# A change to a kernel

A Trainium2 kernel in raw Bass. Each change is traced through the code before it is run; then its result is given, and at the end why.

## The inputs

From the reference program:

~~~python
D_MODEL = 1024
BATCH = 1
SEQ = 1024
DEPTH = 1
DEC_BATCH = 8
DEC_SEQ = 1
PAST_LEN = 1024
PAGE_SIZE = 128
HEAD_DIM = 64
H_FOX = 6
H_SB = 6
FOX_W = H_FOX * HEAD_DIM
SB_W = H_SB * HEAD_DIM
D_LRU = D_MODEL - FOX_W - SB_W
LRU_BLOCKS = 4
LRU_BW = D_LRU // LRU_BLOCKS
LRU_C = 8.0
LRU_CONV = 4
D_FF = 2816
FFN_CONV = 3
Q_BLOCK = 128
DN_ALPHA = (2 * DEPTH) ** 0.25
DN_BETA = (8 * DEPTH) ** -0.25
LN_EPS = 1e-5
FGATE_BIAS = 3.0
IN_SIZES = (FOX_W, FOX_W, FOX_W, H_FOX, SB_W, SB_W, SB_W, D_LRU, D_LRU)
IN_SCALES = (1.0, 1.0, DN_BETA, 1.0, 1.0, 1.0, DN_BETA, 1.0, 1.0)
IN_SPLITS = tuple(int(v) for v in np.cumsum(IN_SIZES)[:-1])
kernel_name = "hybrid_fox_sb_rglru_step"
~~~

The reference program's inputs, by name, type and shape:

~~~text
x_prompt: float32 [1, 1024, 1024]
x_sample: float32 [8, 1, 1024]
cache_fox_k: float32 [1, 80, 128, 6, 64]
cache_fox_v: float32 [1, 80, 128, 6, 64]
cache_fox_logf: float32 [1, 80, 128, 6]
cache_sb_k: float32 [1, 80, 128, 6, 64]
cache_sb_v: float32 [1, 80, 128, 6, 64]
state_lru_h: float32 [1, 8, 256]
state_lru_conv: float32 [1, 8, 3, 256]
state_ffn_conv: float32 [1, 8, 2, 2816]
page_table: int32 [8, 8]
c_prompt: float32 [1, 1024]
c_sample: float32 [8, 1024]
w_ada: float32 [1, 1024, 6144]
b_ada: float32 [1, 6144]
w_in: float32 [1, 1024, 2822]
b_fgate: float32 [1, 6]
w_lru_conv: float32 [1, 4, 256]
b_lru_conv: float32 [1, 256]
w_rgate: float32 [1, 4, 64, 64]
b_rgate: float32 [1, 256]
w_igate: float32 [1, 4, 64, 64]
b_igate: float32 [1, 256]
lru_lambda: float32 [1, 256]
w_out: float32 [1, 1024, 1024]
ln1_g: float32 [1, 1024]
ln1_b: float32 [1, 1024]
w_up: float32 [1, 1024, 5632]
w_ffn_conv: float32 [1, 3, 2816]
b_ffn_conv: float32 [1, 2816]
w_down: float32 [1, 2816, 1024]
ln2_g: float32 [1, 1024]
ln2_b: float32 [1, 1024]
~~~

## The kernel

This version passes the check below. Parts that the changes do not touch are left out, as marked.

~~~python
import concourse.bass as bass
from concourse import mybir
from concourse.alu_op_type import AluOpType as ALU
from contextlib import ExitStack
F32 = mybir.dt.float32
F32R = mybir.dt.float32r
I32 = mybir.dt.int32
ACT = mybir.ActivationFunctionType
AX = mybir.AxisListType
ds = bass.ds
P = 128
def hybrid_step(nc, i, o):
    SEQ, D = i["x_prompt"].shape[1:]
    NB = i["x_sample"].shape[0]
# ... lines 15 to 17 left out
    KT = D // P
    TT = SEQ // P
    HD = i["cache_fox_k"].shape[4]
    H = i["cache_fox_k"].shape[3]
    W = H * HD
    WT = W // P
    DL = i["state_lru_h"].shape[2]
    LT = DL // P
    DFF = i["w_down"].shape[1]
    FT = DFF // P
    NPG = i["page_table"].shape[1]
    NPOOL = i["cache_fox_k"].shape[1]
    NC = NB + 1
# ... lines 31 to 34 left out
    assert CH * NCH == TOK and CH % 2 == 0
    w_in = i["w_in"][0].rearrange("(k p) n -> p k n", p=P)
    w_ada = i["w_ada"][0].rearrange("(k p) n -> p k n", p=P)
    with ExitStack() as ctx:
        def sb(name, shape, dt=F32):
            return ctx.enter_context(nc.sbuf_tensor(name, shape, dt))
        def sem(name):
            return ctx.enter_context(nc.semaphore(name))
        def sems(name, n):
            return [sem(f"{name}{k}") for k in range(n)]
        f_scr = nc.dram_tensor("f_scr", [2, H, SEQ], F32).ap()
        sq_scr = nc.dram_tensor("sq_scr", [NB, 2 * W], F32).ap()
        ps = ctx.enter_context(nc.psum_tensor("ps", [P, 8, 512], F32))
        psA, psB, psT = ps[:, 0:3], ps[:, 3:6], ps[:, 6:8]
        proj_ps = (psA, psB)
# ... lines 50 to 58 stand in the diff
        NVB = 4 * FT
        NVC = NB * 3 * LT + NB * LT
        NVD = NB * 2 * FT
        vecT = sb("vecT", [P, NVA + NVB + NVC + NVD])
        w_raw = sb("w_raw", [P, 4, KT, P])
        w_hi = sb("w_hi", [P, 2, KT, P], F32R)
        w_lo = sb("w_lo", [P, 2, KT, P], F32R)
        misc = sb("misc", [P, TOK])
        ada_rows = misc[:, 0:1024].rearrange("c (a n) -> c a n", a=2)
        ones = sb("ones", [P, 1])
        sel = sb("sel", [P, NC])
        ln_st = sb("ln_st", [P, 2, 16])
        stA = ExitStack()
        def sbA(name, shape, dt=F32):
            return stA.enter_context(nc.sbuf_tensor(name, shape, dt))
        table = sbA("table", [1, NB * NPG], I32)
# ... lines 75 to 77 left out
        stV = ExitStack()
        vec_rows = stV.enter_context(nc.sbuf_tensor("vec_rows", [P, 6, P], F32))
        cT = stV.enter_context(nc.sbuf_tensor("cT", [P, KT, 32], F32))
        stV.close()
# ... lines 82 to 86 left out
        st = ExitStack()
        x_rows = st.enter_context(nc.sbuf_tensor("x_rows", [P, TT, D], F32))
        st.close()
        st7 = ExitStack()
        def sb7(name, shape, dt=F32):
            return st7.enter_context(nc.sbuf_tensor(name, shape, dt))
        r_t = sb7("r_t", [P, LT, TOK])
# ... lines 94 to 120 left out
        xs_rows = xrT[0:NB, 1, 0:D]
        h_full = xgT[:, :, 0:512]
# ... lines 123 to 125 left out
        w_ada1 = st8a.enter_context(nc.sbuf_tensor("w_ada1", [P, 2, KT, 512], F32))
# ... lines 127 to 156 left out
        at = (WT + 1) * R48
# ... lines 158 to 172 left out
        A_SLH = A_SLC + NB * 3 * LT
        A_SFC = NVA + NVB + NVC
        resT = sb("resT", [P, KT, TOK])
        st8 = ExitStack()
        def sb8(name, shape, dt=F32):
            return st8.enter_context(nc.sbuf_tensor(name, shape, dt))
        wo_hi = sb8("wo_hi", [P, KT - 2, KT, P], F32R)
        wo_lo = sb8("wo_lo", [P, KT - 2, KT, P], F32R)
        x_hat = sb8("x_hat", [P, 3, D])
        xs_hat = sb8("xs_hat", [NB, 2, D])
# ... lines 183 to 186 left out
        st8.close()
        GMAX = 6
        GROUPS = []
        while sum(GROUPS) < FT:
            left = -(-(FT - sum(GROUPS)) // GMAX)
            GROUPS.append(-(-(FT - sum(GROUPS)) // left))
        st9 = ExitStack()
        def sb9(name, shape, dt=F32):
            return st9.enter_context(nc.sbuf_tensor(name, shape, dt))
# ... lines 196 to 199 left out
        u_g = sb9("u_g", [P, TOK])
        ffn_cols = sb9("ffn_cols", [P, FT, 2 + NB])
        g_tmp = sb9("g_tmp", [P, NB])
        ffn_2 = sb9("ffn_2", [2 + NB, 2, 8, P])
        st9.close()
        ln2g, ln2b = u_a[:, 0:D], u_c[:, 0:D]
        ffn_rows = (ffn_2[:, 0], ffn_2[:, 1], misc[0:2 + NB, 0:8 * P].rearrange("r (f p) -> r f p", p=P))
        y_tile = (u_g[:, 0:D], w_raw[:, 2].rearrange("p k n -> p (k n)"), w_raw[:, 3].rearrange("p k n -> p (k n)"))
# ... lines 208 to 221 stand in the diff
        s_aev = sem("s_aev")
        s_one = sem("s_one")
        s_xt = sem("s_xt")
        s_hf = sem("s_hf")
        s_hhi = sem("s_hhi")
        s_hlo = sem("s_hlo")
        s_hs = sem("s_hs")
        s_wl = sems("s_wl", 2)
        s_whi = sem("s_whi")
        s_wlo = sem("s_wlo")
        s_pm = sem("s_pm")
# ... lines 233 to 237 left out
        s_kl = sems("s_kl", 2)
        s_ql = sems("s_ql", 2)
# ... lines 240 to 244 left out
        s_tab = sem("s_tab")
# ... lines 246 to 255 left out
        s_vl = sems("s_vl", 2 * NPG)
        d_v = sem("d_v")
        d_ac = sem("d_ac")
        g_wl = sems("g_wl", 2)
# ... lines 260 to 262 left out
        g_ev = sems("g_ev", 2)
        o_pm = sem("o_pm")
        o_ev = sem("o_ev")
        n_x = sems("n_x", 2)
# ... lines 267 to 287 left out
        y_s = sems("y_s", 3)
# ... lines 289 to 322 left out
        PRE = NCH * PHASES[0]
# ... lines 324 to 349 left out
        def halves(u):
            t, qb, c = UNITS[u]
            if qb < 4:
                at = 2 * qb % 8
                return at, at + 1
            at = (8 + 4 * (qb - 4)) % 8
# ... lines 356 to 362 left out
        at = PRE
# ... lines 364 to 378 left out
        order = [("k", 0)]
# ... lines 380 to 396 left out
        def dense_bank(u):
            return (psA[:, 2], psB[:, 2])[u % 2] if u < PRE else ps_dense
        def score_bank(u):
            return ps[:, u % 2 * 2:u % 2 * 2 + 2]
        ADA_AFTER = {1: 0, 3: 1, 5: 2, 7: 3, 9: 4, 11: 5, 13: 6, 14: 7}
# ... lines 402 to 404 left out
        R_CONV = 7 * LT + 1
        R_LOGA = R_CONV + 4 + LT
        R_ONE = R_LOGA + 3
        R_COLS = R_ONE + 2 + LT + 2 + 1
# ... lines 409 to 413 left out
        def y_bank(n):
            return (psT[:, 0:2], psB[:, 1:3])[n % 2]
        SPANS = [(0, 3 * P), (5 * P, TOK), (3 * P, 5 * P)]
        TILES = [(0, 1, 2), (5, 6, 7, TT), (3, 4)]
        ORDER = [tt for tiles in TILES for tt in tiles]
        AT = {tt: n for n, tt in enumerate(ORDER)}
        SAMPLED = 1
        D_AT = 3 * KT
        H2_AT = [(), (), (), (), (), (0, 1, 2), (3, 4, 5), (6, 7)]
        def tok_cols(tt):
            return slice(tt * P, tt * P + P) if tt < TT else slice(SEQ, TOK)
        def mm_bank(m):
            return (psA, psB)[m % 2][:, 0]
# ... lines 427 to 434 stand in the diff
        pools = (i["cache_fox_k"][0].rearrange("n t h d -> n t (h d)"),
                 i["cache_sb_k"][0].rearrange("n t h d -> n t (h d)"))
        ALPHA = 2.0 ** 0.25
        EPS = 1e-5
        NF = [sum(GROUPS[:k]) for k in range(len(GROUPS) + 1)]
        G_UP0 = [KT + 2 * NF[k] + KT * k for k in range(len(GROUPS))]
        G_DN0 = [KT + 2 * NF[k + 1] + KT * k for k in range(len(GROUPS))]
# ... lines 442 to 445 left out
        xs_rows_d = i["x_sample"].rearrange("b t d -> (b t) d")
        vpools = (i["cache_fox_v"][0].rearrange("n t h d -> n t (h d)"),
                  i["cache_sb_v"][0].rearrange("n t h d -> n t (h d)"))
        y_rows_d = o["y_prompt"][0].rearrange("(t p) d -> p t d", p=P)
        def v_pages(engine, b, kind):
            for p in range(NPG):
                page = engine.value_load(table[0:1, ds(b * NPG + p, 1)], min_val=0, max_val=NPOOL - 1)
                engine.wait_ge(d_v, 2 * NPG * b + NPG * kind + p + 1)
# ... lines 454 to 503 stand in the diff
                ada_load(ADA1 + 2 + k, k % 2, ADA1 + 1 + k)
                if n:
                    w_load(n)
            sp.dma_start(bfg[:], i["b_fgate"].rearrange("a h -> h a")).then_inc(s_c, 16)
            def f_load(t):
                for par in range(2):
                    r0 = 64 * par + 32 * (t % 2)
                    src = f_scr[:, 2 * t + par]
                    sp.dma_start(f_rq[r0:r0 + 2].bitcast(F32), src).then_inc(s_fl, 16)
                    sp.dma_start(f_rk[r0 + 2:r0 + 4].bitcast(F32), src).then_inc(s_fl, 16)
# ... lines 514 to 521 left out
            sp.dma_start(o["p_fox_logf"][0, 0].rearrange("(t p) h -> p t h", p=P), lg_out[:, 0:TT]).then_inc(s_lo_, 16)
            sp.dma_start(o["s_fox_logf"][0, :, 0], lg_out[0:NB, TT]).then_inc(s_lo_, 16)
            sp.wait_ge(s_tab, 16)
            def pages(b, kind, j):
                r = NB * kind + b
                sp.wait_ge(s_km, 2 * r + 2)
                row = sq_scr[ds(b, 1), kind * W:kind * W + W].to_broadcast([P, W])
                sp.dma_start(q_row[:, j], row).then_inc(s_ql[j], 16)
                for half in range(2):
                    sp.wait_ge(s_kfree, 2 * r + half + 1)
                    for x in range(NPG // 2):
                        p = NPG // 2 * half + x
                        page = sp.value_load(table[0:1, ds(b * NPG + p, 1)], min_val=0, max_val=NPOOL - 1)
                        if kind == 0:
                            sp.dma_start(lf_pages[:, p, ds(b, 1), :].rearrange("p a h -> p (a h)"),
                                         i["cache_fox_logf"][0][ds(page, 1)].rearrange("a t h -> (a t) h")).then_inc(s_lf, 16)
                        sp.dma_start(k_page[:, half, x], pools[kind][ds(page, 1)].rearrange("a t w -> (a t) w")).then_inc(s_kl[half], 16)
# ... lines 539 to 549 left out
            sp.dma_start(o["s_lru_conv"][0, :, 0:2], i["state_lru_conv"][0, :, 1:3]).then_inc(s_cc, 16)
            sp.dma_start(o["s_ffn_conv"][0, :, 0:1], i["state_ffn_conv"][0, :, 1:2]).then_inc(s_cc, 16)
            def g_load(m, slot, src, nk=KT):
                sp.wait_ge(g_ws, m + 1)
                sp.dma_start(w_raw[:, slot, 0:nk], src).then_inc(g_wl[slot], 16)
            sp.wait_ge(s_wlo, NIN)
# ... lines 556 to 589 left out
            sp.wait_ge(u_l, FT)
            sp.dma_start(ln2g[:], i["ln2_g"].to_broadcast([P, D])).then_inc(y_b, 16)
            sp.dma_start(ln2b[:], i["ln2_b"].to_broadcast([P, D])).then_inc(y_b, 16)
            for c in range(3):
                nf = min(8, FT - 8 * c)
                sp.wait_ge(y_f, 2 * c + 2)
                src, cols = ffn_rows[c][:, 0:nf], slice(8 * c * P, (8 * c + nf) * P)
                sp.dma_start(o["p_ffn_conv"][0, 0, :, cols].rearrange("r (f p) -> r f p", p=P), src[0:2]).then_inc(y_fs, 16)
                sp.dma_start(o["s_ffn_conv"][0, :, 1, cols].rearrange("r (f p) -> r f p", p=P), src[2:2 + NB]).then_inc(y_fs, 16)
# ... lines 599 to 613 left out
        def _(pool):
            nc.gpsimd.memset(ident[:], 0.0).then_inc(s_idz, 1)
# ... lines 616 to 654 left out
            for n, tt in enumerate(ORDER):
                rows = P if tt < TT else NB
                pool.wait_ge(y_g, n + 1)
                nc.gpsimd.tensor_tensor(y_tile[n % 3][0:rows], y_tile[n % 3][0:rows], ln2b[0:rows], ALU.add).then_inc(y_o, 1)
        @block.vector
        def _(dve):
# ... lines 661 to 664 left out
            nc.vector.scalar_tensor_tensor(out=c_rows, in0=c_rows, scalar=1.0, in1=c_half,
                                           op0=ALU.add, op1=ALU.mult).then_inc(s_csil, 1)
            dve.wait_ge(s_const, 2)
            for half in range(2):
                for e in range(2):
                    rows, full = slice(64 * half, 64 * half + 64), slice(64 * e, 64 * e + 64)
                    nc.vector.tensor_copy(sel2[rows, e], ident[full])
                    nc.vector.tensor_copy(mk[rows, :, e], mask_f[full])
            dve.wait_ge(s_vt, 1)
            nc.vector.tensor_reduce(sel[:], ident[:].rearrange("p (j c) -> p c j", c=32)[:, 0:NC], AX.X, ALU.add)
            nc.vector.memset(cT[:, :, NC:32], 0.0)
            nc.vector.tensor_copy(cT[:, :, 0:NC], psT[:, 0, 0:KT * NC].rearrange("p (k c) -> p k c", c=NC)).then_inc(s_vte, 1)
            dve.wait_ge(s_vt, 2)
            nc.vector.tensor_copy(vecT[:, 0:NVA + NVB + NVC], psT[:, 1, 0:NVA + NVB + NVC]).then_inc(s_vte, 1)
            nc.vector.tensor_copy(vecT[:, A_SFC:A_SFC + NVD], psT[:, 0, 0:NVD]).then_inc(s_vte, 1)
            dve.wait_ge(s_vte, 3)
            def mod_evict(n, chunk, bank):
                dve.wait_ge(s_atr, n + 1)
# ... lines 683 to 692 stand in the diff
                dve.wait_ge(s_wl[slot], 16 * (n // 2 + 1))
                if n >= 2:
                    dve.wait_ge(s_pm, NCH * (n - 1))
                V.tensor_copy(w_hi[:, slot, :, 0:cols], w_raw[:, slot, :, 0:cols]).then_inc(s_whi, 1)
# ... lines 697 to 714 stand in the diff
            dve.wait_ge(s_hs, 2)
            nc.vector.tensor_copy(acts_hi[:, :, SEQ:TOK], hs_full[:]).then_inc(s_hs, 1)
            dve.wait_ge(s_hs, 3)
            nc.vector.tensor_tensor(acts_lo[:, :, SEQ:TOK], hs_full[:], acts_hi[:, :, SEQ:TOK].bitcast(F32), ALU.subtract).then_inc(s_hs, 1)
            def reduce(r):
                kind, b, half = r // (2 * NB), r // 2 % NB, r % 2
                dve.wait_ge(s_km, r + 5)
                V.tensor_reduce(scores[:, kind, NPG // 2 * half:NPG // 2 * half + NPG // 2, b],
                                k_page[:, half].rearrange("p a (h d) -> p a h d", d=HD), AX.X, ALU.add).then_inc(s_kfree, 1)
            def step(ins):
                ins.then_inc(s_fc, 1)
            def gates_logit():
                dve.wait_ge(s_c, 48)
                dve.wait_ge(s_pe, NCH * 4)
                step(V.tensor_scalar(lgT, lgT, bfg[:, 0:1], -1.0, ALU.add, ALU.mult))
                dve.wait_ge(s_fc, 1)
                step(V.tensor_scalar(fg_e, lgT, BIG, None, ALU.min))
            def gates_sum():
# ... lines 733 to 738 left out
                step(V.tensor_tensor_scan(fcum, ones[0:H].to_broadcast([H, SEQ]), lgT[:, 0:SEQ], 0.0, ALU.mult, ALU.add))
# ... lines 740 to 743 left out
            def mod_more(k):
                mod_evict(ADA1 + k, ADA1 + k, psT[:, 1, 0:4 * NC])
# ... lines 746 to 761 left out
            dve.wait_ge(s_aev, ADA_N)
            V.tensor_scalar(modT[:, 4 * KT:5 * KT], modT[:, 4 * KT:5 * KT], 1.0, None, ALU.add).then_inc(s_one, 1)
            dve.wait_ge(s_fp, 1)
            V.tensor_copy(lg_out[:, 0:TT], ps_val[:, 0:TT * H].rearrange("p (t h) -> p t h", h=H))
            V.tensor_copy(lg_out[0:NB, TT], ps_val[0:NB, TT * H:TT * H + H]).then_inc(s_fp, 1)
# ... lines 767 to 811 left out
            dve.wait_ge(s_pm, NCH * NIN)
# ... lines 813 to 894 left out
            def v_units(t):
                for i4 in range(NB // 2):
                    for kind in range(2):
# ... lines 898 to 901 left out
                        V.scalar_tensor_tensor(out=d_acc[:, kind], in0=V_BANKS[2 * i4 + kind][0:R48, 0:W], scalar=d_grp[:, b:b + 1],
                                               in1=d_acc[:, kind], op0=ALU.mult, op1=ALU.add).then_inc(d_ac, 1)
# ... lines 904 to 930 left out
            def split_into(m, slot, round_, hi, lo, nk=KT):
                dve.wait_ge(g_wl[slot], 16 * round_)
                V.tensor_copy(hi, w_raw[:, slot, 0:nk]).then_inc(g_wh, 1)
                dve.wait_ge(g_wh, m + 1)
                V.tensor_tensor(lo, w_raw[:, slot, 0:nk], hi.bitcast(F32), ALU.subtract).then_inc(g_ws, 1)
# ... lines 936 to 963 left out
            V.tensor_tensor(ln_f[:, 1], ln_f[:, 1], modT[:, 3 * KT:4 * KT, 0], ALU.add).then_inc(n_k, 1)
            def norm_rows(n, rows, src, sem_, sq, inc0):
# ... lines 966 to 972 left out
                V.tensor_scalar(st[:, 14:15], st[:, 13:14], EPS, None, ALU.add).then_inc(sem_, 1)
# ... lines 974 to 982 left out
            def sample_gates():
                dve.wait_ge(o_ev, (SAMPLED + 1) * KT)
                V.tensor_tensor(resT[:, :, SEQ:TOK], resT[:, :, SEQ:TOK], modT[:, 2 * KT:3 * KT, 1:NC], ALU.mult).then_inc(n_s, 1)
            def norm_tile(n, tt):
                if tt < TT:
                    dve.wait_ge(n_x[n % 2], 16 * (sum(1 for x in ORDER[:n] if x < TT and AT[x] % 2 == n % 2) + 1))
# ... lines 989 to 993 left out
                src = y_bank(n)[0:rows].rearrange("p a n -> p (a n)")
                V.scalar_tensor_tensor(out=x, in0=x, scalar=ALPHA, in1=src, op0=ALU.mult, op1=ALU.add).then_inc(n_r, 1)
# ... lines 996 to 998 left out
                if tt < TT:
                    dst, c = x_hat[:, tt - SPANS[[c for c in range(3) if tt in TILES[c]][0]][0] // P], [c for c in range(3) if tt in TILES[c]][0]
                    if c:
                        dve.wait_ge(n_b, KT * c)
                else:
                    dst = xs_hat[:, 1]
                V.tensor_scalar(dst, x, st[:, 12:13], st[:, 15:16], ALU.subtract, ALU.mult).then_inc(n_r, 1)
# ... lines 1006 to 1023 left out
            V.tensor_tensor(hs2[:, 0], hs2[:, 0], over_b(vecT[:, A_L1B:A_L1B + KT]), ALU.add).then_inc(n_s, 1)
            dve.wait_ge(n_s, 1 + 2)
            V.tensor_scalar(resT[:, :, SEQ:TOK], hs2[:, 0], ALPHA, None, ALU.mult)
            V.tensor_tensor(hs2[:, 1], hs2[:, 0], modT[:, k1, 1:NC], ALU.mult).then_inc(n_s, 1)
            dve.wait_ge(n_s, 1 + 3)
            V.tensor_tensor(hs2[:, 1], hs2[:, 1], modT[:, 3 * KT:4 * KT, 1:NC], ALU.add).then_inc(n_s, 1)
# ... lines 1030 to 1034 left out
            sfc = vecT[:, A_SFC:A_SFC + NVD].rearrange("p (b k f) -> p b k f", k=2, f=FT)
            def wc(n, F):
                return vecT[:, ds(A_WFC + n * FT + F, 1)]
            def conv(k, F):
                dve.wait_ge(g_ev[0], KT // 2 * (k + 1) + F + 2)
                V.tensor_scalar(u_c[:], u_a[:], wc(2, F), vecT[:, ds(A_BFC + F, 1)], ALU.mult, ALU.add).then_inc(u_d, 1)
                dve.wait_ge(u_d, 3 * F + 1)
                for n in (1, 0):
                    d = 2 - n
                    V.scalar_tensor_tensor(out=u_c[:, d:SEQ], in0=u_a[:, 0:SEQ - d], scalar=wc(n, F), in1=u_c[:, d:SEQ], op0=ALU.mult, op1=ALU.add)
                    V.scalar_tensor_tensor(out=u_c[:, SEQ:TOK], in0=sfc[:, :, n, ds(F, 1)].rearrange("p b a -> p (b a)"), scalar=wc(n, F),
                                           in1=u_c[:, SEQ:TOK], op0=ALU.mult, op1=ALU.add).then_inc(u_d, 1)
                    if n == 1:
                        dve.wait_ge(u_d, 3 * F + 2)
            def gated(k, f, F):
                dve.wait_ge(u_g_, F + 1)
                dve.wait_ge(g_pm, G_UP0[k] + 2 * f + 4)
                V.tensor_tensor(u_g[:].rearrange("p (c n) -> p c n", c=NCH), u_g[:].rearrange("p (c n) -> p c n", c=NCH),
                                psB[:, :, 0:CH], ALU.mult).then_inc(g_ev[1], 1)
                dve.wait_ge(g_ev[1], KT // 2 * (k + 1) + F + 2)
                V.tensor_copy(g_hi[:, ds(f, 1)], u_g[:].rearrange("p (a n) -> p a n", a=1)).then_inc(u_h, 1)
                dve.wait_ge(u_h, F + 1)
                V.tensor_tensor(g_lo[:, ds(f, 1)], u_g[:].rearrange("p (a n) -> p a n", a=1), g_hi[:, ds(f, 1)].bitcast(F32), ALU.subtract).then_inc(u_l, 1)
# ... lines 1058 to 1066 left out
            def down(k, t, last):
                for j in range(2):
# ... lines 1069 to 1083 left out
                    V.tensor_tensor(acc[:, SEQ:TOK], acc[:, SEQ:TOK], g_tmp[:], ALU.add).then_inc(u_s, 1)
# ... lines 1085 to 1100 left out
            def down_add(c, m):
# ... lines 1102 to 1107 left out
                if c == SAMPLED:
                    V.tensor_tensor(g_tmp[:], mm_bank(m)[:, SEQ - a:TOK - a], modT[:, 5 * KT + m, 1:NC], ALU.mult).then_inc(o_ev, 1)
                    dve.wait_ge(o_ev, D_AT + n + 1)
                    V.tensor_tensor(resT[:, m, SEQ:TOK], resT[:, m, SEQ:TOK], g_tmp[:], ALU.add).then_inc(u_s, 1)
# ... lines 1112 to 1114 left out
            def norm2(n):
                rows = P if ORDER[n] < TT else NB
# ... lines 1117 to 1121 left out
            def scale2(n):
                rows = P if ORDER[n] < TT else NB
# ... lines 1124 to 1134 left out
            for c in range(1, 4):
                at = [AT[tt] for tt in TILES[c - 1]]
                for m in range(KT):
                    if c < 3:
                        down_add(c, m)
                        n = (m - 1) // 2
                        if m % 2 == 1 and n < len(at):
                            norm2(at[n])
                            if n >= 1:
                                scale2(at[n - 1])
                    elif m < len(at):
                        norm2(at[m])
                        if m >= 1:
                            scale2(at[m - 1])
# ... lines 1149 to 1154 stand in the diff
                act.wait_ge(s_amm, n + 1)
# ... lines 1156 to 1172 stand in the diff
            smps = [o[k][0].rearrange("b t h d -> (b t) (h d)") for k in ("s_fox_k", "s_sb_k", "s_fox_v", "s_sb_v")]
            def evict(u):
                n, c = divmod(u, NCH)
                kind, x = IN_TILES[n]
                a, b = c * CH, min(c * CH + CH, SEQ)
                bank = dense_bank(u)
                act.wait_ge(s_pm, u + 1)
                if c == 0:
# ... lines 1181 to 1195 left out
                else:
                    if c == NCH - 1:
                        A.activation(smpT[:, smp_at(kind, x)], bank[:, b - a:CH], ACT.Copy)
                    if kind == "q":
                        last = A.activation(qT[:, x, a:b], bank[:, 0:b - a], ACT.Identity, scale=SCALE)
# ... lines 1201 to 1208 left out
            def to_tokens(kind, x):
# ... lines 1210 to 1215 left out
                slot = 1 if (kind, x) == ("k", 0) else x % 2
# ... lines 1217 to 1220 left out
                A.activation(tok[:, slot].rearrange("p (a t) n -> p a (t n)", a=2), psT, ACT.Copy).then_inc(t_e, 1)
                act.wait_ge(t_e, n + 1)
                act.dma_start(toks[kind, x // WT][:, :, x % WT * P:x % WT * P + P], tok[:, slot]).then_inc(s_so, 16)
                stored += 1
            def take_turned(u):
# ... lines 1226 to 1229 left out
                A.activation(pt[:, u % 2, :, 0:n], psT[:, :, 0:n], ACT.Copy).then_inc(t_e, 1)
# ... lines 1231 to 1237 left out
            def odds(u):
# ... lines 1239 to 1250 left out
                at = SEQ - nk + 512 * c
                A.activation(stick[:, x % 2 * 2:x % 2 * 2 + 2, at:at + n], score_bank(u)[:, :, 0:n], ACT.Sigmoid, scale=-1.0).then_inc(b_z, 1)
# ... lines 1253 to 1256 left out
            def w_load(n):
                act.wait_ge(s_wlo, n - 1)
                act.dma_start(w_raw[:, n % 2], w_in[:, :, in_col(n):in_col(n) + P]).then_inc(s_wl[n % 2], 16)
            for u in range(PRE):
# ... lines 1261 to 1264 left out
                if u == NCH * 3:
                    act.wait_ge(s_vt, 4)
                    query_rows(0, ps_val, s_te, 1)
                if u == NCH * 4 - 1:
# ... lines 1269 to 1272 left out
                    A.activation(fg_e, fg_e, ACT.Ln, bias=1.0).then_inc(s_fa, 1)
# ... lines 1274 to 1276 left out
            for g in range(NU + V_LAG):
# ... lines 1278 to 1289 left out
                if g == UP + 2:
                    act.wait_ge(f_s, UP)
                    for par in range(2):
                        src = f_scr[:, 2 * (WT - 1) + par]
                        act.dma_start(f_rq[64 * par:64 * par + 2].bitcast(F32), src).then_inc(s_fl, 16)
                        act.dma_start(f_rk[64 * par + 2:64 * par + 4].bitcast(F32), src).then_inc(s_fl, 16)
# ... lines 1296 to 1299 left out
            act.wait_ge(s_vt, 5)
            A.activation(smp_out[:].rearrange("p (t j) n -> p t (j n)", j=4), psA[0:NB], ACT.Copy).then_inc(s_te, 1)
# ... lines 1302 to 1306 left out
            A.activation(d_f[:], d_f[:], ACT.Exp, bias=d_small[:, 0:1], accum_out=d_small[:, 1:2]).then_inc(d_a, 1)
# ... lines 1308 to 1310 left out
            A.activation(d_e[:], d_e[:], ACT.Ln, bias=1.0).then_inc(d_a, 1)
# ... lines 1312 to 1316 left out
            A.activation(r_c[:, 3], r_c[:, 3], ACT.Ln, bias=1.0).then_inc(r_s, 1)
            act.wait_ge(r_d, R_CONV)
            for g in range(2):
                for t in range(LT):
                    act.wait_ge(r_p, 2 * g + t + 1)
                    A.activation((r_t, r_i)[g][:, t].rearrange("p (c n) -> p c n", c=NCH), proj_ps[t][:, :, 0:CH], ACT.Tanh,
                                 bias=r_c[:, g, t:t + 1], scale=0.5).then_inc(r_s, 1)
# ... lines 1324 to 1331 left out
            def gate_evict(c, m):
# ... lines 1333 to 1337 left out
                A.activation(resT[:, m, a:b], mm_bank(m)[:, 0:b - a], ACT.Identity, scale=modT[:, 2 * KT + m, 0:1]).then_inc(o_ev, 1)
# ... lines 1339 to 1343 left out
            def h2_evict(c, f):
# ... lines 1345 to 1351 left out
                A.activation(h2_full[:, n % 2, 0:b - a], bank, ACT.Identity, bias=ln_f[:, 1, f:f + 1], scale=ln_f[:, 0, f:f + 1]).then_inc(n_h, 1)
# ... lines 1353 to 1356 left out
            for c in range(1, 4):
                at = [AT[tt] for tt in TILES[c - 1]]
                for m in range(KT):
                    if c < 3:
                        gate_evict(c, m)
                    if 2 <= m < 2 + len(at):
                        root1(at[m - 2])
# ... lines 1364 to 1366 left out
            for k, gs in enumerate(GROUPS):
                with act.Fori(0, gs) as f:
# ... lines 1369 to 1371 left out
                    A.activation(ffn_cols[:, ds(F, 1)].rearrange("p a n -> p (a n)"), psA[:, 2, CH - NB - 2:CH], ACT.Copy)
                    A.activation(u_a[:].rearrange("p (c n) -> p c n", c=NCH), psA[:, :, 0:CH], ACT.Copy).then_inc(g_ev[0], 1)
# ... lines 1374 to 1376 left out
            for c in range(3):
                nf = min(8, FT - 8 * c)
                act.wait_ge(y_f, 2 * c + 1)
                A.activation(ffn_rows[c][:, 0:nf].rearrange("r f n -> r (f n)"), psA[0:2 + NB, 1:3].rearrange("p a n -> p (a n)")[:, 0:nf * P],
                             ACT.Copy).then_inc(y_f, 1)
            for n, tt in enumerate(ORDER):
                rows = P if tt < TT else NB
                roots(n, rows, y_d, y_q, 5 * n + 3)
                if n >= 3:
                    act.wait_ge(y_s[n % 3], 16 * (n // 3))
                act.wait_ge(y_d, 5 * n + 5)
                A.activation(y_tile[n % 3][0:rows], y_bank(n)[0:rows].rearrange("p a n -> p (a n)"), ACT.Identity,
                             bias=ln_st[0:rows, n % 2, 14:15], scale=ln_st[0:rows, n % 2, 15:16]).then_inc(y_n, 1)
        @block.tensor
        def _(pe):
            pe.wait_ge(s_ident, 1)
            pe.wait_ge(s_csil, 2)
# ... lines 1394 to 1409 stand in the diff
                    last = nc.tensor.matmul(dst[g], cT[:, k], w[:, k], start=k < 4, stop=k >= KT - 4)
                last.then_inc(s_amm, 1)
            def ada_turn(slot, dst):
# ... lines 1413 to 1444 stand in the diff
                if u >= PRE:
                    pe.wait_ge(s_pe, u)
# ... lines 1447 to 1457 stand in the diff
                ada(w_ada1[:, slot], psT[:, 0])
                pe.wait_ge(s_arow, n + 1)
                pe.wait_ge(s_aev, n)
                ada_turn(slot, psT[:, 1])
            def query_rows(kind, bank):
                for t in range(WT):
                    last = nc.tensor.transpose(bank[0:NB, t * P:(t + 1) * P], smpT[:, 2 * t + kind], ident[:])
# ... lines 1465 to 1468 left out
            def to_tokens(kind, x):
                turn_free(TURN[kind, x])
                pe.wait_ge(s_pe, NCH * (tile_no(*((kind, x) if kind != "s" else ("q", NP2 - 1))) + 1))
                if kind == "s":
                    query_rows(1, psT[:, 0]).then_inc(t_m, 1)
                    return
                src = kT[:, x % 2] if kind == "k" else vT
                for q in range(TT):
                    last = nc.tensor.transpose(psT[:, q // 4, q % 4 * P:q % 4 * P + P], src[:, q * P:(q + 1) * P], ident[:])
                last.then_inc(t_m, 1)
            def scores_of(u):
# ... lines 1480 to 1489 left out
                rows, keys = slice(qb * P, qb * P + P), slice(512 * c, 512 * c + n)
# ... lines 1491 to 1500 left out
                if diag:
                    at = qb % 4 * P
                    for e in range(2):
                        for hd in range(2):
                            r = slice(HD * hd, HD * hd + HD)
                            last = nc.tensor.matmul(bank[:, hd, at:at + P], sel2[r, e], mk[r, 0 if fox else 1, e], start=False, stop=e == 1)
                last.then_inc(f_s, 1)
            def turn(u):
# ... lines 1509 to 1511 left out
                else:
                    pe.wait_ge(b_wa, step_of(u) - WT * TT + 1)
                    pe.wait_ge(b_wb, step_of(u) - WT * TT + 1)
                turn_free(TURN["u", u])
                for hd in range(2):
                    for b in range(width(u) // P):
                        last = nc.tensor.transpose(psT[:, hd, b * P:b * P + P], pr[:, halves(u)[hd], b * P:b * P + P], ident[:])
                last.then_inc(t_m, 1)
            def values(u):
# ... lines 1521 to 1526 left out
                        pe.wait_ge(v_e, 2 * t + qb // 4)
                    else:
                        pe.wait_ge(s_fp, 2)
                for b in range(width(u) // P):
                    kb = 4 * c + b
                    for hd in range(2):
                        r = slice(HD * hd, HD * hd + HD)
# ... lines 1534 to 1553 stand in the diff
                if u == NCH * 5 - 1:
                    pe.wait_ge(s_te, 1)
                    pe.wait_ge(s_fc, 4)
                    for q in range(TT):
                        nc.tensor.transpose(ps_val[:, q * H:(q + 1) * H], lgT[:, q * P:(q + 1) * P], ident[0:H, 0:H])
                    nc.tensor.transpose(ps_val[0:NB, TT * H:TT * H + H], lgT[:, SEQ:TOK], ident[0:H, 0:H]).then_inc(s_fp, 1)
                if u == NCH * 5 + 1:
                    pe.wait_ge(s_arow, ADA_N)
                    pe.wait_ge(s_aev, ADA_N)
                    to_tokens("k", 0)
            pe.wait_ge(s_pe, PRE)
            for g in range(NU + V_LAG):
# ... lines 1566 to 1571 left out
                for u in SLOT_DENSE.get(g, ()):
                    dense(u)
# ... lines 1574 to 1576 left out
            for t in range(WT):
                for j in range(4):
                    last = nc.tensor.transpose(psA[0:NB, t, j * P:(j + 1) * P], smpT[:, 2 * WT + 4 * t + j], ident[:])
            last.then_inc(s_vt, 1)
# ... lines 1581 to 1587 left out
            for p in range(NPG):
                dst = slice(p % 4 * P, p % 4 * P + P)
# ... lines 1590 to 1596 left out
            nc.tensor.matmul(psA[0:R48, 2, 1:2], d_spread[:].rearrange("p b h -> p (b h)"), ones[0:H], start=True, stop=True).then_inc(d_t, 1)
# ... lines 1598 to 1600 left out
            nc.tensor.matmul(psA[0:NB, 2, 0:R48], d_grp[:], d_diag[:], start=True, stop=True).then_inc(d_t, 1)
# ... lines 1602 to 1606 left out
            nc.tensor.matmul(psT[0:R48, 1, 0:W], d_self[:], smp_out[:, 2:4 * WT:4], start=True, stop=True).then_inc(d_t, 1)
# ... lines 1608 to 1631 left out
            for kind in range(2):
                for v in range(WT):
                    at = (kind * WT + v) * R48
# ... lines 1635 to 1660 left out
            def to_rows(n, src):
                cols, dst = tok_cols(ORDER[n]), y_bank(n)
# ... lines 1663 to 1692 left out
            for c in range(1, 4):
                at = [AT[tt] for tt in TILES[c - 1]]
# ... lines 1695 to 1705 left out
            pe.wait_ge(n_r, 6 * (AT[TT] + 1))
# ... lines 1707 to 1727 left out
            def down_project(c, m):
# ... lines 1729 to 1731 left out
                if n < 2:
                    pe.wait_ge(g_ev[n], KT // 2 * len(GROUPS) + FT + 1)
                    pe.wait_ge(u_l, FT)
# ... lines 1735 to 1752 left out
            for c in range(1, 4):
                at = [AT[tt] for tt in TILES[c - 1]]
# ... lines 1755 to 1792 left out
~~~

## The check

Each version is built for the chip and then run in the instruction-level simulator with its race detector on. The run must end, and the outputs must be finite and agree with the reference within bounds. A version can fail by a data race, a semaphore race, a deadlock, NaN or inf, wrong values, a read of memory that it has not written, or a refusal by the build. The simulator fills memory that was never written with NaN and refuses most reads of bytes that still belong to an earlier tile. The race detector takes semaphore waits and drains, with what follows from them, as order. Queue order serves between TensorE's matmuls and transposes, except in the row-tile case below; on another engine it does not order a compute instruction's write after an earlier compute instruction's read, whatever the distance. It also counts as data races, when nothing orders them, two engines on one PSUM bank and 32-partition quadrant, reads included; two matmuls from different row tiles of one tiling mode into one bank and quadrant; and two Pool instructions in which different Q7 cores both read or both write the same 16 partitions, the cores being counted from each operand's start partition. A wait on an engine's compute instruction covers its earlier compute instructions. Most reads of SBUF or PSUM bytes last written under another tensor's name are refused, padding included.

## Change 1, to the kernel above

~~~diff
--- before.py
+++ after.py
@@ -50,9 +50,6 @@
         ps_val, ps_dense = psB[:, 1], psB[:, 2]
         ident = sb("ident", [P, P])
         acts_hi = sb("acts_hi", [P, KT, TOK], F32R)
-        st0 = ExitStack()
-        w_ada_early = st0.enter_context(nc.sbuf_tensor("w_ada_early", [P, 2, KT, 512], F32))
-        st0.close()
         acts_lo = sb("acts_lo", [P, KT, TOK], F32R)
         modT = sb("modT", [P, 6 * KT, NC])
         NVA = 6 * KT + 4 * LT + 4 * LT + 2 * KT
@@ -208,14 +205,14 @@
         wd_hi, wd_lo = acts_hi[:, :, 0:D], acts_lo[:, :, 0:D]
         s_c = sem("s_c")
         s_small = sem("s_small")
-        s_x = sems("s_x", 2)
+        s_x = sems("s_x", 3)
         s_idz = sem("s_idz")
         s_ident = sem("s_ident")
         s_csil = sem("s_csil")
         s_ctanh = sem("s_ctanh")
         s_vt = sem("s_vt")
         s_vte = sem("s_vte")
-        s_al = sems("s_al", 4)
+        s_al = sems("s_al", 2)
         s_amm = sem("s_amm")
         s_arow = sem("s_arow")
         s_atr = sem("s_atr")
@@ -427,8 +424,11 @@
         def h2_bank(n):
             return psA[:, 1 + n % 2]
         V_BANKS = [psA[:, 0], psA[:, 1], psA[:, 2], psB[:, 0], psB[:, 1], psB[:, 2], psT[:, 0], psT[:, 1]]
+        def chunk_of(n):
+            return KT // 2 * (n // KT) + n % (KT // 2), n // (KT // 2) % 2
         block = ctx.enter_context(nc.Block())
         ADA1 = 2 * KT * P // 512
+        ADA_COL = [0, 2, 1, 3, *range(4, 6 * KT * P // 512)]
         ADA_N = 6 * KT * P // 512
         assert ADA1 == 4 and ADA_N == ADA1 + 2 * WT + 2
         NSMALL = 16
@@ -454,50 +454,30 @@
                 engine.dma_start(v_page[:, kind, p], vpools[kind][ds(page, 1)].rearrange("a t w -> (a t) w")).then_inc(s_vl[NPG * kind + p], 16)
         @block.sync
         def _(sp):
-            small = 0
-            def load(dst, src):
-                nonlocal small
-                small += 16
-                sp.dma_start(dst, src).then_inc(s_small, 16)
             sp.dma_start(c_rows[0:1], i["c_prompt"]).then_inc(s_c, 16)
             sp.dma_start(c_rows[1:NC], i["c_sample"]).then_inc(s_c, 16)
             for n in range(2):
-                sp.dma_start(w_ada1[:, n], w_ada[:, :, n * 512:n * 512 + 512]).then_inc(s_al[n], 16)
-            at = 0
-            for name in ("b_ada", "w_lru_conv", "b_lru_conv", "b_rgate", "b_igate", "lru_lambda", "ln1_g", "ln1_b"):
-                src = i[name]
-                if len(src.shape) == 3:
-                    src = src.rearrange("a b c -> a (b c)")
-                src = src.rearrange("a (r p) -> (a r) p", p=P)
-                load(vec_rows[at:at + src.shape[0], 0], src)
-                at += src.shape[0]
-            load(vec_rows[0:3 * FT, 1], i["w_ffn_conv"].rearrange("a k (f p) -> (a k f) p", p=P))
-            load(vec_rows[3 * FT:4 * FT, 1], i["b_ffn_conv"].rearrange("a (f p) -> (a f) p", p=P))
-            load(vec_rows[0:NB * 3 * LT, 2], i["state_lru_conv"].rearrange("a b k (f p) -> (a b k f) p", p=P))
-            load(vec_rows[NB * 3 * LT:NVC, 2], i["state_lru_h"].rearrange("a b (f p) -> (a b f) p", p=P))
-            sfc = i["state_ffn_conv"].rearrange("a b k (f p) -> (a b k f) p", p=P)
-            for n in range(3):
-                r = min(P, NVD - n * P)
-                load(vec_rows[0:r, 3 + n], sfc[n * P:n * P + r])
-            load(xs_rows, i["x_sample"].rearrange("b t d -> (b t) d"))
-            sp.dma_start(table[:], i["page_table"].rearrange("b n -> (b n)").rearrange("(a n) -> a n", a=1)).then_inc(s_tab, 16)
-            assert small == 16 * NSMALL
-            for n in range(2, ADA1):
-                sp.dma_start(w_ada_early[:, n - 2], w_ada[:, :, n * 512:n * 512 + 512]).then_inc(s_al[n], 16)
+                sp.dma_start(w_ada1[:, n], w_ada[:, :, ADA_COL[n] * 512:ADA_COL[n] * 512 + 512]).then_inc(s_al[n], 16)
             xv = i["x_prompt"][0].rearrange("(t p) d -> p t d", p=P)
             def ada_load(n, slot, free):
                 sp.wait_ge(s_amm, free)
-                sp.dma_start(w_ada1[:, slot], w_ada[:, :, ds(n * 512, 512)]).then_inc(s_al[slot], 16)
+                sp.dma_start(w_ada1[:, slot], w_ada[:, :, ds(ADA_COL[n] * 512, 512)]).then_inc(s_al[slot], 16)
             def w_load(n):
                 if n >= 2:
                     sp.wait_ge(s_wlo, n - 1)
                 cols = H if IN_TILES[n][0] == "f" else P
                 sp.dma_start(w_raw[:, n % 2, :, 0:cols], w_in[:, :, in_col(n):in_col(n) + cols]).then_inc(s_wl[n % 2], 16)
+            sp.dma_start(x_rows[:, :, 0:D // 2], xv[:, :, 0:D // 2]).then_inc(s_x[0], 16)
+            for n in range(2, ADA1):
+                ada_load(n, n % 2, n - 1)
+            w_load(0)
             for h in range(2):
-                sp.dma_start(x_rows[:, h * TT // 2:(h + 1) * TT // 2], xv[:, h * TT // 2:(h + 1) * TT // 2]).then_inc(s_x[h], 16)
-                w_load(h)
+                t = slice(h * TT // 2, (h + 1) * TT // 2)
+                sp.dma_start(x_rows[:, t, D // 2:D], xv[:, t, D // 2:D]).then_inc(s_x[1 + h], 16)
+            w_load(1)
+            sp.dma_start(table[:], i["page_table"].rearrange("b n -> (b n)").rearrange("(a n) -> a n", a=1)).then_inc(s_tab, 16)
             for j in range(2):
-                ada_load(ADA1 + j, j, j + 1)
+                ada_load(ADA1 + j, j, ADA1 + j - 1)
             for n in (2, 3):
                 w_load(n)
             for k, n in enumerate((4, None, 5, None, 6, 7)):
@@ -683,10 +663,12 @@
                 rows = bank.rearrange("p (k c) -> p k c", c=NC)
                 nc.vector.tensor_tensor(modT[:, ds(4 * chunk, 4)], rows, vecT[:, ds(4 * chunk, 4)].rearrange("p (k c) -> p k c", c=1).to_broadcast([P, 4, NC]),
                                         ALU.add).then_inc(s_aev, 1)
-            for n in range(ADA1):
-                mod_evict(n, n, psB[:, n % 2, 0:4 * NC])
-            dve.wait_ge(s_aev, ADA1)
-            nc.vector.tensor_scalar(modT[:, KT:2 * KT], modT[:, KT:2 * KT], 1.0, None, ALU.add).then_inc(s_one, 1)
+            def mod_pair(fh):
+                for n in range(2 * fh, 2 * fh + 2):
+                    mod_evict(n, ADA_COL[n], psT[:, 1, 0:4 * NC] if fh else psB[:, n % 2, 0:4 * NC])
+                dve.wait_ge(s_aev, 2 * fh + 2)
+                k = slice(KT + KT // 2 * fh, KT + KT // 2 * (fh + 1))
+                nc.vector.tensor_scalar(modT[:, k], modT[:, k], 1.0, None, ALU.add).then_inc(s_one, 1)
             V = nc.vector
             def split(n):
                 slot, cols = n % 2, H if IN_TILES[n][0] == "f" else P
@@ -697,18 +679,19 @@
                 dve.wait_ge(s_whi, n + 1)
                 V.tensor_tensor(w_lo[:, slot, :, 0:cols], w_raw[:, slot, :, 0:cols], w_hi[:, slot, :, 0:cols].bitcast(F32),
                                 ALU.subtract).then_inc(s_wlo, 1)
-            for h in range(2):
-                if h == 1:
+            for fh in range(2):
+                if fh == 1:
                     split(0)
-                for f in range(KT):
-                    n = h * KT + f
+                mod_pair(fh)
+                for n in range(KT * fh, KT * fh + KT):
+                    f, h = chunk_of(n)
                     dve.wait_ge(s_hf, n + 1)
                     nc.vector.tensor_copy(acts_hi[:, f, h * 512:h * 512 + 512], h_full[:, n % 2]).then_inc(s_hhi, 1)
                     dve.wait_ge(s_hhi, n + 1)
                     nc.vector.tensor_tensor(acts_lo[:, f, h * 512:h * 512 + 512], h_full[:, n % 2],
                                             acts_hi[:, f, h * 512:h * 512 + 512].bitcast(F32), ALU.subtract).then_inc(s_hlo, 1)
             dve.wait_ge(s_vt, 3)
-            dve.wait_ge(s_one, 1)
+            dve.wait_ge(s_one, 2)
             nc.vector.tensor_tensor(hs_full[:], psB[:, 2, 0:KT * NB].rearrange("p (k b) -> p k b", b=NB), modT[:, KT:2 * KT, 1:NC], ALU.mult).then_inc(s_hs, 1)
             dve.wait_ge(s_hs, 1)
             nc.vector.tensor_tensor(hs_full[:], hs_full[:], modT[:, 0:KT, 1:NC], ALU.add).then_inc(s_hs, 1)
@@ -1149,6 +1132,29 @@
                 scale2(at[-1])
         @block.scalar
         def _(act):
+            small = 0
+            def load(dst, src):
+                nonlocal small
+                small += 16
+                act.dma_start(dst, src).then_inc(s_small, 16)
+            at = 0
+            for name in ("b_ada", "w_lru_conv", "b_lru_conv", "b_rgate", "b_igate", "lru_lambda", "ln1_g", "ln1_b"):
+                src = i[name]
+                if len(src.shape) == 3:
+                    src = src.rearrange("a b c -> a (b c)")
+                src = src.rearrange("a (r p) -> (a r) p", p=P)
+                load(vec_rows[at:at + src.shape[0], 0], src)
+                at += src.shape[0]
+            load(vec_rows[0:3 * FT, 1], i["w_ffn_conv"].rearrange("a k (f p) -> (a k f) p", p=P))
+            load(vec_rows[3 * FT:4 * FT, 1], i["b_ffn_conv"].rearrange("a (f p) -> (a f) p", p=P))
+            load(vec_rows[0:NB * 3 * LT, 2], i["state_lru_conv"].rearrange("a b k (f p) -> (a b k f) p", p=P))
+            load(vec_rows[NB * 3 * LT:NVC, 2], i["state_lru_h"].rearrange("a b (f p) -> (a b f) p", p=P))
+            sfc = i["state_ffn_conv"].rearrange("a b k (f p) -> (a b k f) p", p=P)
+            for n in range(3):
+                r = min(P, NVD - n * P)
+                load(vec_rows[0:r, 3 + n], sfc[n * P:n * P + r])
+            load(xs_rows, i["x_sample"].rearrange("b t d -> (b t) d"))
+            assert small == 16 * NSMALL
             act.wait_ge(s_csil, 1)
             nc.scalar.activation(c_rows, c_half, ACT.Tanh).then_inc(s_ctanh, 1)
             def mod_rows(n, slot, bank, reused=True):
@@ -1156,17 +1162,19 @@
                 if reused:
                     act.wait_ge(s_atr, n - 1)
                 nc.scalar.activation(ada_rows[:, slot], bank, ACT.Copy).then_inc(s_arow, 1)
-            for n in range(ADA1):
-                mod_rows(n, n % 2, psA[:, n % 2], reused=n >= 2)
-            act.wait_ge(s_one, 1)
-            for h in range(2):
-                for f in range(KT):
-                    n = h * KT + f
-                    act.wait_ge(s_xt, n + 1)
-                    if n >= 2:
-                        act.wait_ge(s_hlo, n - 1)
-                    nc.scalar.activation(h_full[:, n % 2], proj_ps[n % 2][:, n // 2 % 2], ACT.Identity,
-                                         bias=modT[:, f, 0:1], scale=modT[:, KT + f, 0:1]).then_inc(s_hf, 1)
+            def modulate(n):
+                f, h = chunk_of(n)
+                act.wait_ge(s_xt, n + 1)
+                if n >= 2:
+                    act.wait_ge(s_hlo, n - 1)
+                nc.scalar.activation(h_full[:, n % 2], proj_ps[n % 2][:, n // 2 % 2], ACT.Identity,
+                                     bias=modT[:, f, 0:1], scale=modT[:, KT + f, 0:1]).then_inc(s_hf, 1)
+            for fh in range(2):
+                for n in range(2 * fh, 2 * fh + 2):
+                    mod_rows(n, n % 2, psT[:, 0] if fh else psA[:, n % 2], reused=n >= 2)
+                act.wait_ge(s_one, fh + 1)
+                for n in range(KT * fh, KT * fh + KT):
+                    modulate(n)
             A = nc.scalar
             toks = {k: o[n][0].rearrange("a (t p) h d -> p (a t) (h d)", p=P)
                     for k, n in ((("k", 0), "p_fox_k"), (("k", 1), "p_sb_k"), (("v", 0), "p_fox_v"), (("v", 1), "p_sb_v"))}
@@ -1394,16 +1402,6 @@
             for k in range(KT):
                 last = nc.tensor.transpose(psT[:, 0, k * NC:(k + 1) * NC], c_rows[:, k * P:(k + 1) * P], ident[0:NC, 0:NC])
             last.then_inc(s_vt, 1)
-            pe.wait_ge(s_small, 16 * NSMALL)
-            pe.wait_ge(s_vte, 1)
-            at = 0
-            for n, r in enumerate((NVA, NVB, NVC)):
-                nc.tensor.transpose(psT[:, 1, at:at + r], vec_rows[0:r, n], ident[0:r, 0:r])
-                at += r
-            for n in range(3):
-                r = min(P, NVD - n * P)
-                last = nc.tensor.transpose(psT[:, 0, n * P:n * P + r], vec_rows[0:r, 3 + n], ident[0:r, 0:r])
-            last.then_inc(s_vt, 1)
             def ada(w, dst):
                 for k in range(KT):
                     g = slice(k % 4 * 32, k % 4 * 32 + 32)
@@ -1413,32 +1411,59 @@
                 for m in range(4):
                     last = nc.tensor.matmul(dst[:, m * NC:(m + 1) * NC], ada_rows[:, slot, m * P:(m + 1) * P], sel[:], start=True, stop=True)
                 last.then_inc(s_atr, 1)
-            for n in range(ADA1 + 1):
-                if n < ADA1:
-                    pe.wait_ge(s_al[n], 16)
-                    if n >= 2:
-                        pe.wait_ge(s_arow, n - 1)
-                    ada(w_ada1[:, n] if n < 2 else w_ada_early[:, n - 2], psA[:, n % 2])
-                if n >= 1:
-                    if n >= 3:
-                        pe.wait_ge(s_aev, n - 2)
-                    pe.wait_ge(s_arow, n)
-                    ada_turn((n - 1) % 2, psB[:, (n - 1) % 2])
+            def x_turn(n):
+                f, h = chunk_of(n)
+                if n % KT == 0:
+                    pe.wait_ge(s_x[n // KT], 16)
+                if n == KT + KT // 2:
+                    pe.wait_ge(s_x[2], 16)
+                if n >= 4:
+                    pe.wait_ge(s_hf, n - 3)
+                for q in range(TT // 2):
+                    last = nc.tensor.transpose(proj_ps[n % 2][:, n // 2 % 2, q * P:(q + 1) * P],
+                                               x_rows[:, h * TT // 2 + q, f * P:(f + 1) * P], ident[:])
+                last.then_inc(s_xt, 1)
+            def ada_next(n):
+                pe.wait_ge(s_al[n % 2], 32)
+                pe.wait_ge(s_arow, n)
+                ada(w_ada1[:, n % 2], psT[:, 0])
+            def ada_next_turn(n):
+                pe.wait_ge(s_arow, n + 1)
+                pe.wait_ge(s_aev, n)
+                ada_turn(n % 2, psT[:, 1])
+            pe.wait_ge(s_vte, 1)
+            pe.wait_ge(s_al[0], 16)
+            ada(w_ada1[:, 0], psA[:, 0])
+            pe.wait_ge(s_small, 16 * NSMALL)
+            at = 0
+            for n, r in enumerate((NVA, NVB, NVC)):
+                nc.tensor.transpose(psT[:, 1, at:at + r], vec_rows[0:r, n], ident[0:r, 0:r])
+                at += r
+            for n in range(3):
+                r = min(P, NVD - n * P)
+                last = nc.tensor.transpose(psT[:, 0, n * P:n * P + r], vec_rows[0:r, 3 + n], ident[0:r, 0:r])
+            last.then_inc(s_vt, 1)
+            pe.wait_ge(s_al[1], 16)
+            ada(w_ada1[:, 1], psA[:, 1])
+            for n in range(2):
+                pe.wait_ge(s_arow, n + 1)
+                ada_turn(n, psB[:, n])
             for k in range(KT):
                 last = nc.tensor.transpose(psB[:, 2, k * NB:(k + 1) * NB], xs_rows[:, k * P:(k + 1) * P], ident[0:NB, 0:NB])
             last.then_inc(s_vt, 1)
-            pe.wait_ge(s_aev, ADA1)
-            for h in range(2):
-                pe.wait_ge(s_x[h], 16)
-                for f in range(KT):
-                    n = h * KT + f
-                    if n >= 4:
-                        pe.wait_ge(s_hf, n - 3)
-                    for q in range(TT // 2):
-                        last = nc.tensor.transpose(proj_ps[n % 2][:, n // 2 % 2, q * P:(q + 1) * P],
-                                                   x_rows[:, h * TT // 2 + q, f * P:(f + 1) * P], ident[:])
-                    last.then_inc(s_xt, 1)
-            def dense(u):
+            pe.wait_ge(s_aev, 2)
+            for n in range(6):
+                x_turn(n)
+            pe.wait_ge(s_vte, 3)
+            ada_next(2)
+            for n in range(6, KT):
+                x_turn(n)
+            ada_next_turn(2)
+            ada_next(3)
+            ada_next_turn(3)
+            for n in range(KT, KT + 4):
+                x_turn(n)
+            def dense(u, ks=range(KT), ready=None):
                 n, c = divmod(u, NCH)
                 cols = H if IN_TILES[n][0] == "f" else P
                 pe.wait_ge(s_wlo, n + 1)
@@ -1447,11 +1472,14 @@
                 elif u >= 2:
                     pe.wait_ge(s_pe, u - 1)
                 bank = dense_bank(u)
-                for k in range(KT):
+                for k in ks:
+                    if ready is not None:
+                        pe.wait_ge(s_hlo, ready[k])
                     for w, a in ((w_hi, acts_hi), (w_hi, acts_lo), (w_lo, acts_hi)):
                         last = nc.tensor.matmul(bank[0:cols, 0:CH], w[:, n % 2, k, 0:cols], a[:, k, c * CH:(c + 1) * CH],
                                                 start=k == 0 and w is w_hi and a is acts_hi, stop=k == KT - 1 and w is w_lo)
-                last.then_inc(s_pm, 1)
+                if ks[-1] == KT - 1:
+                    last.then_inc(s_pm, 1)
             def ada_more(n, slot, round_):
                 pe.wait_ge(s_al[slot], 16 * round_)
                 pe.wait_ge(s_arow, n)
@@ -1534,20 +1562,22 @@
                         last = nc.tensor.matmul(ps_val[r, qb % 4 * P:qb % 4 * P + P], tok[:, t % 2, kb, r], pt[:, u % 2, hd, b * P:b * P + P],
                                                 start=kb == 0, stop=kb == qb)
                 last.then_inc(v_m, 1)
-            pe.wait_ge(s_wlo, 1)
-            pe.wait_ge(s_hf, 2 * KT)
+            first_half = [KT * (k // 4) + k % 4 + 1 for k in range(KT)]
+            dense(0, range(4), first_half)
+            for k in range(4, KT):
+                x_turn(KT + k)
+                dense(0, range(k, k + 1), first_half)
             for u in range(PRE):
-                if u == 0:
-                    pe.wait_ge(s_hlo, KT)
                 if u == 1:
-                    pe.wait_ge(s_hlo, 2 * KT)
                     pe.wait_ge(s_hs, 1)
+                    dense(1, ready=[h + 4 for h in first_half])
                 if u == 2:
                     pe.wait_ge(s_hs, 4)
-                dense(u)
+                if u >= 2:
+                    dense(u)
                 if u in ADA_AFTER:
                     n = ADA1 + ADA_AFTER[u]
-                    ada_more(n, n % 2, ADA_AFTER[u] // 2 + 2)
+                    ada_more(n, n % 2, ADA_AFTER[u] // 2 + 3)
                 if u == NCH * 3:
                     pe.wait_ge(s_pe, NCH * 3)
                     query_rows(0, ps_val).then_inc(s_vt, 1)
~~~

### Trace

**Step 1. Hunks in order.** KT=8, TT=8, TOK=1032, NCH=3, CH=344.
1. `w_ada_early` (aliasing `acts_lo`) goes.
2. `s_x` grows to 3, `s_al` shrinks to 2.
3. `chunk_of` and `ADA_COL=[0,2,1,3,4..11]` are added.
4. SP loses the small loads; ada chunks 2 and 3 go through the `w_ada1` slots; x is loaded as one feature half, then two quarters; `table` moves later.
5. DVE: `mod_pair(fh)` splits the modulation, and `s_one` now has two early increments.
6. DVE: the split loop follows `chunk_of`, and the hs wait becomes `s_one` 2.
7. ACT issues the 16 small loads.
8. ACT: `mod_rows` for n=2,3 reads psT[:,0], interleaved with `modulate`.
9. PE: vec transposes move behind ada 0; `x_turn`, `ada_next` and `ada_next_turn` are new.
10. `dense` gains `ks` and `ready`, and increments only at the last k.
11. PE: dense(0) is interleaved with x_turn 12..15; `ADA_AFTER` rounds become +3.

**Step 2. Aliasing of the removed buffer and of x_rows.** `w_ada_early` was closed before `acts_lo` was allocated, so its removal moves no later address. Could the x_rows load now hit live bytes (vec_rows, cT, xs_rows)? Their left-out neighbours hide the addresses. The removed SP code, however, issued the x_rows DMAs after no SP wait at all, so an overlap with anything read early would already have raced in a version stated to pass. The new load also has no wait, and asks for no more.

**Step 3. Small loads on ACT.** Count: 8 names, 2 FFN, 2 LRU, 3 sfc, 1 xs = 16, which matches NSMALL. One total wait, `s_small` 256, covers all of them. They stand before `act.wait_ge(s_csil, 1)` and need nothing themselves. `small` is local to the ACT function, so `nonlocal` binds.

**Step 4. Ada slots.** Slot 0: load 0 gives s_al[0]=16. `ada_load(2,0,1)` waits s_amm 1, which ada 0 raises after reading slot 0 and after PE saw 16. `ada_next(2)` waits 32. Slot 1: load 3 waits s_amm 2 and PE waits 32. Next, `ada_load(4,0,3)` waits s_amm 3 and `ada_load(5,1,4)` waits 4. `ada_more` for n=4 (u=1) has round 0//2+3=3, so 48; n=5 (u=3) has round 3 on slot 1; n=11 (k=7) has round 6, and slot 1 has had loads 1,3,5,7,9,11 = 96. The counts agree, and no two loads on one semaphore are in flight together.

**Step 5. Columns.** n=0,1 evict to ADA_COL 0,2: modT 0..3 and 8..11, the shift and scale for f 0..3. n=2,3 fill 4..7 and 12..15. `mod_pair` adds 1 to 8..11, then 12..15. chunk_of: n 0..3 is f 0..3 h 0; 4..7 is f 0..3 h 1; 8..11 is f 4..7 h 0; 12..15 is f 4..7 h 1. Thus `modulate` needs s_one 1 for n<8 and 2 afterwards, exactly `s_one, fh + 1`. DVE writes modT 4..7 while ACT may read 0..3; these are different bytes.

**Step 6. x arrival.** x_turn(0) waits s_x[0], all tokens of features 0..511, enough for n 0..7. n=8 waits s_x[1] (tokens 0..511, upper features), and n=12 waits s_x[2]. Both are right for the h in use.

**Step 7. Early PSUM.** cT goes through psT[:,0]; DVE reads it, raising s_vte 1, and PE waits that before ada 0 and before the vec transposes reuse the bank. Ada 0,1 write psA 0,1; the turns write psB 0,1. x_turn 0..3 use psA0, psB0, psA1, psB1: ACT's reads finished by s_arow 2, DVE's by s_aev 2, both waited. xs transposes use psB2 alone.

`ada_next(2)` writes psT0 after `s_vte, 3`, when DVE has copied both vec banks. Turn 2 writes psT1. ada_next(3) waits s_arow 3, so ACT has read psT0; turn 3 waits s_aev 3, so DVE has read psT1. `ada_more(4)` waits s_arow 4, and the later turn waits `s_aev, n`=4. ada_rows slots 0 and 1 are rewritten after s_atr 1 and 2. Every bank reuse has a semaphore behind it.

**Step 8. Does the interleave deadlock?** PE x_turn 0..5 needs s_hf up to 2, from modulate 0,1 after s_one 1; DVE reaches that after s_atr 2, already issued. x_turn 7 needs s_hf 4; ACT modulate 3 needs s_hlo 2, from DVE. PE turn 2 waits s_arow 3: ACT runs mod_rows(2) after modulate 7, needing x_turn 7 (issued) and s_hlo 6. DVE then runs split(0), waiting s_wl[0] 16. SP's w_load(0) sits behind ada_load(3), s_amm 2, reached early. DVE mod_evict 2,3 follow the turns. PE x_turn 8..11 needs s_hf 5..8, all from the first half. Neither SP, ACT nor DVE waits on a later PE instruction here; the chain closes.

**Step 9. Interleaved dense.** first_half = 1,2,3,4,9,10,11,12. dense(0) covers columns 0..343, h=0: k=0 needs chunk 0 (s_hlo 1), k=4 chunk 8 (s_hlo 9), k=7 chunk 11 (s_hlo 12). Before k=4 PE does x_turn 12, waiting s_hf 9: modulate 8 is possible since x_turn 8 came earlier. x_turn 15 waits s_hf 12. dense(1), columns 344..687, crosses halves and needs both: ready is 5..8 and 13..16, and a count of 13 also contains chunk 8. Good. u=2 keeps `s_hs, 4`.

The accumulation group in psA[:,2] is open while transposes land in psA0/1 and psB0/1. The Trainium skill's PSUM page clears written bits per bank and quadrant, so the group is untouched. Only k=0 has start. `s_pm` is incremented once, on the call ending at k=7. ACT's reads of the x banks are in other banks than psA2.

dense(1) writes psB2 after s_hs 1, DVE's read of the xs rows. DVE gets there after chunk 15, whose x_turn precedes dense(1); no cycle.

**Step 10. Dropped wait `s_hf` 16 and x_rows life.** s_hlo 16, waited in dense(1) k=7, implies all s_hf. x_turn 15 precedes the last matmul of dense(0), so anyone waiting on s_pm 1 also follows the last x_rows read. h_full slot reuse keeps `s_hlo, n - 1`.

**Step 11. Shifted count of s_one.** The modT[4KT..] increment now raises 2 to 3. Could a waiter expecting 2 pass early? No such wait is printed besides the changed ones; any would be in left-out lines. Printed consumers of that range (hs2 with k1, ln_f) are on DVE, the writer itself, long after `dve.wait_ge` on later DVE counts such as `n_s`, and a wait covers the engine's earlier instructions. No printed line fails.

**Step 12. Weighing.** No fault is found in the printed lines. The riskiest new access is psT reuse by `ada_next(2)` amid the vec copies, closed by `pe.wait_ge(s_vte, 3)`; next is the split accumulation of dense(0), closed by `ready[k]`. The residue is the unseen s_one waiters and the unseen addresses. The forecast is a pass.

Verdict before the run: it passes the check (chance of passing: 82 in 100).

### Result

The version passed the check. It also gave the right result on a Trainium2 chip.

## Why change 1 passed

A near version failed with a data race:

~~~text
RaceCondition: Single-core race (core 0)
WRITE(w_ada1) without proper synchronization with prior op WRITE(w_ada1) that updates s_al0 to 32, but this WRITE only waited on s_al0 >= 16. Both are SDMA packets (numbered per (queue, engine) ring, over the whole run, in the order their producers registered them): prior is packets on HWDGE queue of SP (qSPDynamicHW) engines 0,1,2,3,4,5,6,7,8,9,10,11,12,13,14,15 (#5 on engine 0); current is packets on HWDGE queue of SP (qSPDynamicHW) engines 0,1,2,3,4,5,6,7,8,9,10,11,12,13,14,15 (#12 on engine 0): same ring (engine 0), but no packet from #5 up to (not including) #12 carries DMB or WB, and a b [cut]
[cut]
~~~

From that version to this one:

~~~diff
--- before.py
+++ after.py
@@ -478,5 +478,5 @@
             sp.dma_start(table[:], i["page_table"].rearrange("b n -> (b n)").rearrange("(a n) -> a n", a=1)).then_inc(s_tab, 16)
             for j in range(2):
-                ada_load(ADA1 + j, j, j + 1)
+                ada_load(ADA1 + j, j, ADA1 + j - 1)
             for n in (2, 3):
                 w_load(n)
~~~

The place where the near version broke is the third fill of a `w_ada1` slot. Before the change, chunks 2 and 3 had `w_ada_early` with their own `s_al[2]` and `s_al[3]`, so load 4 was only the second fill of slot 0, and `ada_load(ADA1 + j, j, j + 1)`, a wait for `s_amm` 1, was enough. Now load 2 is the second fill, itself behind `s_amm` 1, and load 4 is the third.

The near version kept `j + 1`. Load 4's own wait was then only for the product of chunk 0, which had itself seen `s_al[0]` at 16; SP's earlier wait for `s_amm` 2, made for load 3, adds, of the `s_al` counts, only `s_al[1]` at 16. Nothing ordered it after load 2, the write that brings `s_al0` to 32. The message names that pair: two WRITEs of `w_ada1` on SP's queue. The DMA page of the Trainium skill gives the rule: two DMAs on one engine or queue are not ordered, and only the full completion count shows that data has landed.

`ADA1 + j - 1` gives 3 and 4. `s_amm` 3 comes from `ada_next(2)`, which runs after `pe.wait_ge(s_al[n % 2], 32)`, so load 2 has landed and its product has been taken. Load 5 gets the same from `s_amm` 4. The message, the two differing lines and the page agree.

The trace in hindsight. Step 4 decided it: `ada_load(4,0,3)` waits `s_amm` 3, raised after PE waited 32 on slot 0, which is the ordering the near version lacked. Its counts recompute, 48 for the round of chunk 4 and 96 for chunk 11 included.

Step 11 is false in "Printed consumers of that range (hs2 with k1, ln_f) are on DVE": the printed `ln_f` line reads `modT[:, 3*KT:4*KT, 0]`, not 4*KT to 5*KT, and the value of `k1` is not printed. Step 2's "The new load also has no wait" holds only for the first `x_rows` load: the two quarter loads stand on SP behind the `s_amm` 1 and 2 waits of `ada_load`. Step 5's overlap, "DVE writes modT 4..7 while ACT may read 0..3", cannot occur: DVE waits `s_hf` 8 before `mod_pair(1)`, so `modulate` 0 to 7 are done.

Steps 2 and 11 rested partly on left-out addresses and `s_one` waiters. The pass settles both for the checked run. Step 12 ranked the `psT` reuse as riskier than the slot refill that actually failed nearby; no run shows a fault there.

To carry over. When a change folds loads from a separate buffer into rotating slots, recount which consumer each later refill waits for: check that the waits behind that refill, its own or those of the engines it waited for, include one for the slot's latest load, because queue order does not order two DMAs that write the same bytes.
